# A change to a kernel

A Trainium2 kernel in raw Bass. Each change is traced through the code before it is run; then its result is given, and at the end why.

## The inputs

From the reference program:

~~~python
D_MODEL = 1024
BATCH = 1
SEQ = 512
DEPTH = 1
CHUNK = 64
N_META = 16
Q_BLOCK = 128
HEAD_DIM = 64
N_HEADS_FOX = 8
N_HEADS_SB = 8
WIDTH_FOX = N_HEADS_FOX * HEAD_DIM
WIDTH_SB = N_HEADS_SB * HEAD_DIM
D_FF = 2816
CONV_WIDTH = 3
EPS = 1e-6
SPLIT_SIZES = (WIDTH_FOX, WIDTH_FOX, WIDTH_FOX, N_HEADS_FOX,
               WIDTH_SB, WIDTH_SB, WIDTH_SB, D_MODEL, D_MODEL)
PROJ_WIDTH = sum(SPLIT_SIZES)
SPLIT_POINTS = tuple(sum(SPLIT_SIZES[:i + 1]) for i in range(len(SPLIT_SIZES) - 1))
PLE_DIM = 256
GLA_HEADS = 4
GLA_DK = 128
GLA_DV = 256
GLA_LOWRANK = 16
GLA_TAU = 16.0
GLA_CHUNK = 64
DSA_HEADS = 8
DSA_LATENT = 128
IDX_HEADS = 8
IDX_DIM = 64
TOPK_MAX = 256
REL_BUCKETS = 32
REL_MAX_DIST = 128
IN_SIZES = (
    GLA_HEADS * GLA_DK,
    GLA_HEADS * GLA_DK,
    GLA_HEADS * GLA_DV,
    GLA_HEADS * GLA_DV,
    GLA_LOWRANK,
    DSA_HEADS * DSA_LATENT,
    DSA_LATENT,
    IDX_HEADS * IDX_DIM,
    IDX_DIM,
    IDX_HEADS,
    2 * D_MODEL,
)
def setup_inputs(seed=0):
    out = dict(first_inputs(seed))
    for name, value in second_inputs(seed + 1).items():
        if name != "x":
            out[name + "_2"] = value
    return out
def setup_inputs(seed=0):
    import zlib
    import numpy as np
    out = dict(_drawn_inputs(seed))
    spreads = {}
    factors = {'conv_b': 3.174,
     'ffn1_norm_2': 4.269,
     'mix_norm_2': 2.676,
     'gla_alpha_b_2': 7.122,
     'gla_out_norm_2': 6.235,
     'ckv_norm_2': 8.0,
     'ffn2_norm_2': 5.075,
     'ple_norm_2': 8.0}
    for name, (base, spread) in spreads.items():
        noise = np.random.default_rng([zlib.crc32(name.encode()), seed]).standard_normal(out[name].shape)
        drawn = base * np.exp(spread * noise) if base else spread * noise
        out[name] = __import__('jax').numpy.asarray(drawn.astype(out[name].dtype))
    for name, factor in factors.items():
        out[name] = (out[name] * factor).astype(out[name].dtype)
    return out
~~~

## The kernel

This version passes the check below. Parts that the changes do not touch are left out, as marked.

~~~python
import math
from contextlib import ExitStack
import numpy as np
import concourse.bass as bass
from concourse import mybir
F32 = mybir.dt.float32
F32R = mybir.dt.float32r
I32 = mybir.dt.int32
ALU = mybir.AluOpType
ACT = mybir.ActivationFunctionType
AX = mybir.AxisListType
P = 128
D = 1024
KC = D // P
META = 16
SEQ = 512
T1 = SEQ + META
HALF = T1 // 2
BANK = 512
FF = 2816
FC = FF // P
# ... lines 22 to 30 left out
U_WOUT = U_O + 4
U_UP = U_WOUT + 4
U_DOWN = U_UP + FC
U_END1 = U_DOWN + FC // 2
U_F1I = U_END1
U_F1O = U_F1I + FC
U_GQK = U_F1O + FC // 2
U_GV = U_GQK + 4
U_SPC = U_GV + 4
U_GR = U_SPC + 2
U_MG1 = U_GR + 4
U_GLAO = U_MG1 + 4
U_IQ = U_GLAO + 4
U_DQ = U_IQ + 2
U_MG2 = U_DQ + 4
U_DSAO = U_MG2 + 4
U_MIXO = U_DSAO + 4
U_F2I = U_MIXO + 4
U_F2O = U_F2I + FC
U_PLEG = U_F2O + FC // 2
U_PLEP = U_PLEG + 4
U_END = U_PLEP + 1
(G_PRE, G_MIX, G_FFN, G_POST, G_F1, G_MIX2, G_GLA, G_F2, G_PLE, G_FIN) = range(0, 80, 8)
# ... lines 54 to 58 left out
C_N = C_BF + 1
class Count:
    def __init__(self, eng, sem):
        self.eng, self.sem, self.n, self.turn = eng, sem, 0, 0
# ... lines 63 to 66 left out
    def wait(self, value=None):
        self.eng.wait_ge(self.sem, self.turn + (self.n if value is None else value))
    def enter(self, turns_done, per_turn):
        self.first, self.per = self.n, per_turn
        self.turn = turns_done * per_turn
    def leave(self, turns):
        assert self.n == self.first + self.per
        self.n, self.turn = self.first + self.per * turns, 0
# ... lines 75 to 94 left out
def layout(v):
    w = v["w_in"][0]
    units = std_units(w, run_of(0, 8)) + row_units(w, 1024)
# ... lines 98 to 126 left out
             v["ffn2_norm_2"][0], v["ple_norm_2"][0], v["final_norm_2"]]
    cvec = np.concatenate([columns(a) for a in gains] + [columns(v["ckv_norm_2"][0]), columns(v["gla_alpha_b_2"][0])]
                          + [columns(v["conv_w"][0][t]) for t in range(3)] + [columns(v["conv_b"][0]), bf], axis=1)
# ... lines 130 to 136 stand in the diff
    with ExitStack() as ctx:
        signals = {}
        def sig(name):
            if name not in signals:
                signals[name] = ctx.enter_context(nc.semaphore(name))
            return signals[name]
        place = {"at": 16512}
        def at(name, shape, dt=F32, offset=None):
            size = int(np.prod(shape[1:])) * 4
            if offset is None:
                offset = place["at"]
                place["at"] += (size + 31) // 32 * 32
            return nc.alloc_sbuf_tensor_at(name, list(shape), dt, offset=offset)
# ... lines 150 to 153 left out
        x_at = place["at"]
        xhi = at("xhi", [P, KC, T1], F32R)
        xlo = at("xlo", [P, KC, T1], F32R)
        arena = place["at"]
        place["at"] += 2 * FC * SEQ * 4
        ident = at("ident", [P, P])
        masks_at = place["at"]
        masks = at("masks", [P, 3 * P + META])
        cv = at("cv", [P, C_N])
# ... lines 163 to 166 left out
        temp = place["at"]
# ... lines 168 to 173 left out
        one_col = small[:, 0:1]
# ... lines 175 to 181 left out
        def bank(i, n=1):
            return ps[:, i * BANK:(i + n) * BANK]
# ... lines 184 to 214 left out
        sb_l = [at(f"sb_l{i}", [P, BANK], offset=att + 2048 * i) for i in range(2)]
        sb_p = [at(f"sb_p{i}", [P, BANK], offset=att + 4096 + 2048 * i) for i in range(2)]
        sb_a = [at(f"sb_a{i}", [P, BANK], offset=att + 8192 + 2048 * i) for i in range(2)]
# ... lines 218 to 224 stand in the diff
        root = [at(f"root{i}", [P, T1], offset=temp + 4 * T1 * (5 + i)) for i in range(3)]
        hhi = at("hhi", [P, FC, SEQ], F32R, offset=arena)
        hlo = at("hlo", [P, FC, SEQ], F32R, offset=arena + 4 * FC * SEQ)
# ... lines 228 to 233 stand in the diff
        gqk = at("gqk", [P, 8, SEQ], offset=arena)
        gvt = at("gvt", [P, 4, D], offset=arena + 16384)
# ... lines 236 to 270 left out
        dl = [at(f"dl{i}", [P, SEQ], offset=temp + 2048 * i) for i in range(3)]
        dpt = [at(f"dpt{i}", [P, SEQ], offset=temp + 6144 + 2048 * i) for i in range(2)]
        dst_ = at("dst", [P, 3, 32], offset=temp + 10240)
# ... lines 274 to 280 stand in the diff
        iwt = per[:, 0:32]
        m8 = per[:, 32:40]
# ... lines 283 to 287 left out
        DI = [(j, hd) for j in range(4) for hd in range(8)]
        ND = len(DI)
# ... lines 290 to 357 left out
        def pair(ap):
            return ap.rearrange("p (c n) -> p c n", c=2)
        def norm_places(n):
            T, at_ = NORMS[n]
            if T == T1:
# ... lines 363 to 373 stand in the diff
            sp.dma_start(cv[:], cvec).then_inc(sig("gains_in"), 16)
            for q in range(4):
# ... lines 376 to 416 left out
        def _(act):
            step = Count(act, sig("act_step"))
            norms, roots = [1], [1]
            def weights_hi(b, pair, first=False):
                act.wait_ge(sig(f"raw_ready{b}"), pair * 16 + 16 * b)
                if not first:
                    act.wait_ge(sig("unit_done"), pair * 2 + (b - 1))
                nc.scalar.copy(whi[b][:], raw[b][:]).then_inc(sig("hi_done"), 1)
            def hi_of(u):
                if u < n_units:
                    weights_hi(u % 2, u // 2, u < 2)
            def rsqrt_of(total, share):
                n = roots[0]
                roots[0] += 1
                y = root[n % 2][:, 0:total.shape[-1]]
                nc.scalar.activation(y, total, ACT.Ln, bias=eps_col, scale=share).then_inc(sig("log_done"), 1)
                act.wait_ge(sig("log_done"), n + 1)
                nc.scalar.activation(y, y, ACT.Exp, scale=-0.5).then_inc(sig("root_done"), 1)
# ... lines 435 to 441 stand in the diff
                    dst = sq[k % 2]
                    if n in BY_PE:
                        if k >= 2:
                            act.wait_ge(sig("sq_used"), 7 * BY_PE.index(n) + k - 1)
                    elif k == 0:
                        dst = sq_sum
                    elif k >= 3:
                        act.wait_ge(sig("sq_added"), 7 * BY_ADDING.index(n) + k - 2)
                    nc.scalar.activation(dst[:, 0:T], view(k), ACT.Square).then_inc(sig("sq_done"), 1)
                if late is not None:
                    hi_of(late)
# ... lines 453 to 464 stand in the diff
            act.dma_start(fw0[:], fw).then_inc(sig("fw_in"), 16)
            act.dma_start(ident[:], ident_c).then_inc(sig("ident_in"), 16)
# ... lines 467 to 595 left out
            for m in range(8):
# ... lines 597 to 600 left out
                for c in (m, 8 + m):
                    nc.scalar.activation(gates[:, c, :], gates[:, c, :], ACT.Sigmoid).then_inc(sig("gate_on"), 1)
                act.wait_ge(sig("y_sum"), m + 1)
                nc.scalar.copy(yhi[:, m, :], yt[2 * (m % 2)][:]).then_inc(sig("y_hi"), 1)
            for u in range(U_WOUT, U_UP - 1):
# ... lines 606 to 612 stand in the diff
                act.wait_ge(sig("gate_ready"), i + (done + 1))
                if not first:
                    act.wait_ge(sig("prod"), i + done)
                return func(i)
            def conv_gate(i):
                nc.scalar.activation(gact[:], cg[:], ACT.Gelu_apprx_tanh).then_inc(sig("gate_act"), 1)
            def hidden_hi(i, unit0, done):
                b = (unit0 + 1) % 2
                weights_hi(b, i + ((unit0 + 1 - b) // 2 + 1))
                act.wait_ge(sig("prod"), i + (done + 1))
                nc.scalar.copy(hhi[:, bass.ds(i * 2, 2), :], cvl[:]).then_inc(sig("hid_hi"), 1)
            hidden_act(0, True, U_UP, 0, conv_gate)
            hidden_hi(0, U_UP, 0)
            with act.Fori(1, FC // 2) as i:
                hidden_act(i, False, U_UP, 0, conv_gate)
# ... lines 628 to 655 stand in the diff
            act.dma_start(relb[:], rel_bias).then_inc(sig("aux_in"), 16)
# ... lines 657 to 663 stand in the diff
                    act.wait_ge(sig("evac2"), u - U_GQK)
            def side_out(u0, c, dst, src, func, scale=1.0):
                if c % 2 == 0:
                    act.wait_ge(sig("side_half"), (0 if u0 == U_GR else 4) + c // 2 + 1)
                    nc.scalar.activation(dst, src, func, scale=scale).then_inc(sig("side_out"), 1)
# ... lines 669 to 772 left out
            for n in range(ND + 3):
# ... lines 774 to 784 left out
                                         accum_out=dst_[:, 1, n:n + 1]).then_inc(sig("da_exp"), 1)
                m = n - 3
# ... lines 787 to 816 stand in the diff
                if k >= 3:
                    act.wait_ge(sig("sq_added"), 7 * BY_ADDING.index(8) + k - 2)
                nc.scalar.activation(sq[k % 2][:, 0:SEQ] if k else sq_sum[:, 0:SEQ], hview(k), ACT.Square
                                     ).then_inc(sig("sq_done"), 1)
# ... lines 821 to 830 left out
        def _(dve):
            step = Count(dve, sig("dve_step"))
            norms, roots = [1], [1]
            vec = nc.vector
            def add_square(n, k):
                T, _ = NORMS[n]
                dve.wait_ge(sig("sq_done"), 8 * n + k + 1)
                if k >= 2:
                    dve.wait_ge(sig("sq_added"), 7 * BY_ADDING.index(n) + k - 1)
                vec.tensor_tensor(sq_sum[:, 0:T], sq_sum[:, 0:T], sq[k % 2][:, 0:T], ALU.add
                                  ).then_inc(sig("sq_added"), 1)
            def refined(total, share, done=None):
# ... lines 843 to 853 left out
                if done is not None:
                    ins.then_inc(sig(done), 1)
                    dve.wait_ge(sig(done), 1)
# ... lines 857 to 859 left out
                return y
            def norm():
# ... lines 862 to 868 stand in the diff
                        if k >= 3:
                            dve.wait_ge(sig("x_ready"), base + k - 2)
                        vec.scalar_tensor_tensor(out=nt[k % 3][:, 0:T], in0=view(k),
                                                 scalar=cv[:, gain + k:gain + k + 1], in1=scale,
# ... lines 873 to 882 stand in the diff
                        if k >= 3:
                            dve.wait_ge(sig("res_ready"), base + k - 2)
                        step.up(vec.scalar_tensor_tensor(out=nt[k % 3][:, 0:T], in0=mix[:, k, 0:T],
                                                         scalar=cv[:, gain + k:gain + k + 1], in1=scale,
                                                         op0=ALU.mult, op1=ALU.mult))
                    if k >= 1:
                        step.wait(step.n - (1 if k < KC else 0))
# ... lines 890 to 895 stand in the diff
            dve.wait_ge(sig("gains_in"), 16)
            for k in range(KC):
                dve.wait_ge(sig("xhi_ready"), k + 1)
                vec.scalar_tensor_tensor(out=xlo[:, k, :], in0=h[:, k, :], scalar=cv[:, G_PRE + k:G_PRE + k + 1],
                                         in1=xhi[:, k, :].bitcast(F32), op0=ALU.mult, op1=ALU.subtract
                                         ).then_inc(sig("x_ready"), 1)
# ... lines 902 to 1127 left out
                vec.tensor_tensor(cvl[:], cvl[:], gact[:], ALU.mult).then_inc(sig("prod"), 1)
# ... lines 1129 to 1136 left out
            step.leave(FC // 2 - 1)
            for m in range(KC):
                if m < KC - 1:
# ... lines 1140 to 1162 stand in the diff
                                      hhi[:, bass.ds(i * 2, 2), :].bitcast(F32), ALU.subtract
                                      ).then_inc(sig("hid_lo"), 1)
                one(0, True)
                with dve.Fori(1, FC // 2) as i:
                    one(i, False)
                for m in range(KC):
                    if m < KC - 1:
                        dve.wait_ge(sig("down_done"), (KC - 1) * layer + m + 1)
                    else:
# ... lines 1172 to 1183 stand in the diff
                    dve.wait_ge(sig("evac2"), u - U_GQK)
                src = pair(bank(2 * (u % 2), 2)) if src is None else src
                if scale is None:
# ... lines 1187 to 1198 left out
            first, second = bank(2 * (u % 2)), bank(2 * (u % 2) + 1)
# ... lines 1200 to 1202 left out
            first, second = bank(2 * (u % 2)), bank(2 * (u % 2) + 1)
# ... lines 1204 to 1211 left out
            scale = refined(bank(1), 1.0 / P)
# ... lines 1213 to 1293 left out
            for k in range(9):
                if k < 8:
                    if k % 2 == 0:
                        scale = refined(bank(4 + k // 2), 1.0 / 256)
# ... lines 1298 to 1317 left out
                vec.tensor_tensor(gc, gc, pair(bank(2 * (u % 2), 2)), ALU.mult).then_inc(sig("evac2"), 1)
# ... lines 1319 to 1348 left out
            for n in range(ND + 3):
# ... lines 1350 to 1370 left out
                m = n - 3
                if 0 <= m < ND:
# ... lines 1373 to 1379 stand in the diff
                dve.wait_ge(sig("unit_done"), u + 1)
                dve.wait_ge(sig("evac2"), u - U_GQK)
# ... lines 1382 to 1387 left out
                vec.tensor_tensor(tc_[:], tc_[:], g1[:, 2 * c:2 * c + 2, :], ALU.add).then_inc(sig("my_ready"), 1)
                dve.wait_ge(sig("my_hi"), c + 1)
                vec.tensor_tensor(myl[:, 2 * c:2 * c + 2, :], tc_[:], myh[:, 2 * c:2 * c + 2, :].bitcast(F32),
                                  ALU.subtract).then_inc(sig("my_lo"), 1)
            for c in range(4):
                u = U_MIXO + c
# ... lines 1394 to 1410 stand in the diff
                else:
                    dve.wait_ge(sig("unit_done"), U_PLEP + 1)
                step.up(vec.tensor_tensor(sgp[:, m, :], sgp[:, m, :], bank(m), ALU.mult))
                step.wait()
                vec.tensor_tensor(hview(m), hview(m), sgp[:, m, :], ALU.add).then_inc(sig("ple_added"), 1)
            scale = refined(bank(4)[:, 0:4], 1.0 / D, "out_scale")
# ... lines 1417 to 1421 left out
        def _(pe):
            mm = nc.tensor.matmul
            norms = [1]
            def tile_products(slot, tile, places, xh, xl, first, last):
                cols = slice(tile * P, (tile + 1) * P)
                for p_, (w, xx) in enumerate(((whi, xh), (whi, xl), (wlo, xh))):
                    for dst, tok in places:
                        ins = mm(dst, w[slot][:, cols], xx(tok), start=first and p_ == 0, stop=last and p_ == 2,
                                 skip_group_check=True)
                return ins
            def places_of(b, c, T):
                if T == T1:
# ... lines 1434 to 1447 stand in the diff
            def norm():
                n = norms[0]
                norms[0] += 1
                T, _ = NORMS[n]
# ... lines 1452 to 1459 stand in the diff
                    pe.wait_ge(sig("sq_done"), 8 * n + k + 1)
                    for tok in parts:
                        ins = mm(total[:, tok], one_col.to_broadcast([P, P]), sq[k % 2][:, tok],
                                 start=(k == 0), stop=(k == KC - 1))
                    ins.then_inc(sig("sq_used" if k < KC - 1 else "total_done"), 1)
# ... lines 1465 to 1470 left out
            def v_tile(u0, j, k, banks):
                w = (u0 + k // 4) % 2
                cols, tok = slice((k % 4) * BANK, (k % 4 + 1) * BANK), v_tokens(j)
# ... lines 1474 to 1616 left out
            for n in range(SB_STEPS):
# ... lines 1618 to 1659 left out
                if m >= 0:
# ... lines 1661 to 1670 left out
                    else:
                        for x_, (head, i, _) in enumerate(SBI[m]):
                            col = 0 if x_ == 0 else BANK - P * (i + 1)
                            to = P * x_
# ... lines 1675 to 1711 left out
            norm()
            def up_pair(i, unit0, T, done, first=False, x_base=None):
# ... lines 1714 to 1735 stand in the diff
                        if freed is not None:
                            pe.wait_ge(sig(freed), pairs - (1 if freed == "hid_hi" else 0))
# ... lines 1738 to 1765 left out
            with pe.Fori(1, FC // 2) as i:
                up_pair(i, U_UP, T1, 0)
# ... lines 1768 to 1782 stand in the diff
                    pe.wait_ge(sig("lo_done"), i + (u0 + 1))
                    if wait_out:
                        pe.wait_ge(sig("evac2"), i + (u0 - 1 - U_GQK))
                    unit(b, SEQ, xh, xl, base, x_sig=x_sig)
                peel = 2 if x_base is not None else 0
                for q in range(peel):
                    one((u0 + q) % 2, q, False, x_base if q == 0 else None)
# ... lines 1790 to 1796 stand in the diff
            mm(bank(5)[0:8, 0:P], relb[:], bucket[:, BANK:BANK + P], start=True, stop=True
               ).then_inc(sig("brow_done"), 1)
            pe.wait_ge(sig("evac2"), U_GR - U_GQK)
# ... lines 1800 to 1820 left out
            def side_left(u0, c):
                if c % 2:
                    pe.wait_ge(sig("evac2"), u0 + c // 2 + 1 - U_GQK)
                else:
                    pe.wait_ge(sig("side_out"), (0 if u0 == U_GR else 4) + c // 2 + 1)
            def side_tiles(u0, first, last, bank_of, before):
                for t in range(first, last):
                    u, c, k = u0 + t // UT, t // KC, t % KC
                    if t % UT == 0:
                        pe.wait_ge(sig("lo_done"), u + 1)
# ... lines 1831 to 1837 stand in the diff
                side_tiles(U_GR, first, last, gr_bank, lambda c: c - 1 if c >= 3 else None)
            pe.wait_ge(sig("iw_ready"), 1)
            gr_tiles(0, UT)
            pe.wait_ge(sig("decay_x"), 1)
            for q in range(1, NG + 4):
# ... lines 1843 to 1872 left out
                if 0 <= m < NG and GI[m][1] == 8:
# ... lines 1874 to 1878 left out
                    d, xs = sd[hd % 2], sx[hd % 2]
# ... lines 1880 to 1893 left out
            for i in range(4):
                u = U_MG1 + i
                pe.wait_ge(sig("lo_done"), u + 1)
                if i == 2:
                    pe.wait_ge(sig("gy_ready"), 7)
# ... lines 1899 to 1910 stand in the diff
            pe.wait_ge(sig("evac2"), U_DQ - U_GQK)
            for m in range(24):
# ... lines 1913 to 1925 left out
            for n in range(ND + 3):
# ... lines 1927 to 1948 left out
                if 0 <= m < ND:
                    j, hd = DI[m]
                    pe.wait_ge(sig("da_pt"), m + 1)
                    if m >= 2:
                        pe.wait_ge(sig("da_lo"), m - 1)
                    for b in range(j + 1):
                        ins = mm(bank(6 + m % 2)[:, 0:P], ckvt[:, b, :], dpt[m % 2][:, b * P:(b + 1) * P],
# ... lines 1956 to 1982 stand in the diff
                                        lambda tok: phi[:, kk, tok], lambda tok: plo[:, kk, tok], kk == 0, kk == 1)
                ins.then_inc(sig("ple_done" if m < KC - 1 else "unit_done"), 1)
            def turn(j, k):
# ... lines 1986 to 2006 left out
def shape_constants():
    r, c = np.arange(P)[:, None], np.arange(P)[None, :]
    q = np.arange(META)[None, :]
    late = r - (P - META)
# ... lines 2011 to 2022 left out
    return np.eye(P, dtype=np.float32), masks.astype(np.float32), packed, onehot
# ... lines 2024 to 2042 left out
~~~

## The check

Each version is built for the chip and then run in the instruction-level simulator with its race detector on. The run must end, and the outputs must be finite and agree with the reference within bounds. A version can fail by a data race, a semaphore race, a deadlock, NaN or inf, wrong values, a read of memory that it has not written, or a refusal by the build. The simulator fills memory that was never written with NaN and refuses most reads of bytes that still belong to an earlier tile. The race detector takes semaphore waits and drains, with what follows from them, as order. Queue order serves between TensorE's matmuls and transposes, except in the row-tile case below; on another engine it does not order a compute instruction's write after an earlier compute instruction's read, whatever the distance. It also counts as data races, when nothing orders them, two engines on one PSUM bank and 32-partition quadrant, reads included; two matmuls from different row tiles of one tiling mode into one bank and quadrant; and two Pool instructions in which different Q7 cores both read or both write the same 16 partitions, the cores being counted from each operand's start partition. A wait on an engine's compute instruction covers its earlier compute instructions. Most reads of SBUF or PSUM bytes last written under another tensor's name are refused, padding included.

## Change 1, to the kernel above

~~~diff
--- before.py
+++ after.py
@@ -130,7 +130,8 @@
     ident, masks, gmask, onehot = shape_constants()
     fw = np.concatenate([fw, np.tile(masks[0:META, P:P + META], (8, 1))], axis=1)
     return {"wstream": stream, "h0": h0, "fw": fw, "cvec": cvec,
-            "alpha_w": v["gla_alpha_w_2"][0], "rel_bias": v["rel_bias_2"], "p2": v["p_2"],
+            "alpha_w": v["gla_alpha_w_2"][0], "rel_bias": v["rel_bias_2"],
+            "p2": np.ascontiguousarray(v["p_2"][0, 0].T.reshape(2, P, SEQ).transpose(1, 0, 2)),
             "ident_c": ident, "masks_c": masks, "gmask_c": gmask, "onehot_c": onehot}
 def build(nc, wstream, h0, fw, cvec, alpha_w, rel_bias, p2, ident_c, masks_c, gmask_c, onehot_c, out):
     n_units = wstream.shape[0]
@@ -218,7 +219,9 @@
         yhi, ylo = xhi, xlo
         mix1 = at("mix1", [P, KC, T1], offset=arena)
         yt = [at(f"yt{i}", [P, T1], offset=temp + 4 * T1 * i) for i in range(4)]
-        mix = at("mix", [P, KC, T1], offset=x_at)
+        mix = at("mix", [P, KC, SEQ], offset=x_at)
+        x2hi = at("x2hi", [P, KC, SEQ], F32R, offset=x_at)
+        x2lo = at("x2lo", [P, KC, SEQ], F32R, offset=x_at + 4 * KC * SEQ)
         sq = [at(f"sq{i}", [P, T1], offset=temp + 4 * T1 * i) for i in range(2)]
         nt = [at(f"nt{i}", [P, T1], offset=temp + 4 * T1 * (2 + i)) for i in range(3)]
         sq_sum = at("sq_sum", [P, T1], offset=temp + 4 * T1 * 8)
@@ -228,6 +231,8 @@
         cg = at("cg", [P, 2, SEQ], offset=temp)
         gact = at("gact", [P, 2, SEQ], offset=temp + 4096)
         cvl = at("cvl", [P, 2, SEQ], offset=temp + 8192)
+        fold = at("fold", [P, SEQ], offset=temp + 12672)
+        sqa = at("sqa", [P, KC, SEQ], offset=arena + 24576)
         fin = at("fin", [P, KC, SEQ], offset=arena)
         outb = [at(f"outb{i}", [P, D], offset=arena + 4 * KC * SEQ + 4096 * i) for i in range(4)]
         assert room >= 19008, room
@@ -274,7 +279,7 @@
         myh = at("myh", [P, 8, SEQ], F32R, offset=arena + 49152)
         myl = at("myl", [P, 8, SEQ], F32R, offset=arena + 65536)
         dt_ = [at(f"dt{i}", [P, 2, SEQ], offset=temp + 4096 * i) for i in range(2)]
-        pin = at("pin", [P, 4, 256], offset=arena + 16384)
+        pin = at("pin", [P, 2, SEQ], offset=arena + 16384)
         phi = at("phi", [P, 2, SEQ], F32R, offset=arena + 20480)
         plo = at("plo", [P, 2, SEQ], F32R, offset=arena + 24576)
         sgp = at("sgp", [P, 8, SEQ], offset=arena + 32768)
@@ -363,11 +368,12 @@
                 scale = regions[:, at_, LO:LO + T1]
                 return scale, [slice(0, HALF), slice(HALF, T1)]
             return bank(at_), [slice(0, SEQ)]
-        up0, f1, g2_, pl = U_UP % 2, U_F1I % 2, U_GQK % 2, U_PLEG % 2
+        up0, f1, g2_, f2 = U_UP % 2, U_F1I % 2, U_GQK % 2, U_F2I % 2
         NORMS = [(T1, 2), (T1, 2 * up0), (T1, 2 * (1 - up0)), (SEQ, 2 * (1 - f1)), (SEQ, 2 * (1 - f1) + 1),
-                 (SEQ, 2 * (1 - g2_)), (SEQ, 4), (SEQ, 2 * (1 - pl))]
-        BY_PE = [2, 4]
-        BY_ADDING = [1, 3, 5, 6, 7, 8]
+                 (SEQ, 2 * (1 - g2_)), (SEQ, 2 * (1 - f2) + 1), (SEQ, 6)]
+        BY_PE = [2]
+        BY_ADDING = [1, 3, 4, 5, 6, 7, 8]
+        FOLDED = [4, 6, 7]
         block = ctx.enter_context(nc.Block())
         @block.sync
         def _(sp):
@@ -435,7 +441,7 @@
             def squares(view, T, wait_source, late=None):
                 n = norms[0]
                 norms[0] += 1
-                if n not in (2, 4):
+                if n != 2:
                     nc.scalar.preload_act_table_set("natural_log_exp_and_others")
                 for k in range(KC):
                     wait_source(k)
@@ -453,12 +459,20 @@
                 act.wait_ge(sig("total_done"), n + 1)
                 total, _ = norm_places(n)
                 rsqrt_of(total, 1.0 / D)
-            def split_x(base, T, late=None):
+            def split_x(turn, x, T):
                 for k in range(KC):
-                    if k == KC // 2 and late is not None:
-                        hi_of(late)
-                    act.wait_ge(sig("nt_ready"), base - KC + k + 1)
-                    nc.scalar.copy(xhi[:, k, 0:T], nt[k % 3][:, 0:T]).then_inc(sig("xhi_ready"), 1)
+                    act.wait_ge(sig("nt_ready"), turn * KC + k + 1)
+                    nc.scalar.copy(x[:, k, 0:T], nt[k % 3][:, 0:T]).then_inc(sig("xhi_ready"), 1)
+            def raw_x(gain, source, before):
+                for k in range(KC):
+                    act.wait_ge(sig(source), before(k))
+                    nc.scalar.activation(x2hi[:, k, :], hview(k), ACT.Copy, scale=cv[:, gain + k:gain + k + 1]
+                                         ).then_inc(sig("xhi_ready"), 1)
+                    nc.scalar.activation(sqa[:, k, :], hview(k), ACT.Square).then_inc(sig("sq_done"), 1)
+            def folded_root(n):
+                norms[0] += 1
+                act.wait_ge(sig("total_done"), n + 1)
+                rsqrt_of(norm_places(n)[0], 1.0 / D)
             for q in range(4):
                 act.dma_start(raw[0][:, q * BANK:(q + 1) * BANK], wstream[0][:, q * BANK:(q + 1) * BANK]
                               ).then_inc(sig(f"first_in{q}"), 16)
@@ -606,7 +620,7 @@
                 hi_of(u + 2)
             squares(lambda k: mix1[:, k, :], T1, lambda k: act.wait_ge(sig("mix_ready"), k // 2 + 1), U_UP + 1)
             squares(lambda k: h[:, k, :], T1, lambda k: act.wait_ge(sig("res_ready"), k + 1))
-            split_x(8, T1)
+            split_x(0, xhi, T1)
             def hidden_act(i, first, unit0, done, func):
                 b = unit0 % 2
                 weights_hi(b, i + ((unit0 - b) // 2 + 1))
@@ -628,28 +642,26 @@
                 hidden_hi(i, U_UP, 0)
             for u in range(U_DOWN, U_END1 - 1):
                 hi_of(u + 2)
-            squares(lambda k: mix[:, k, 0:SEQ], SEQ, lambda k: act.wait_ge(sig("down_evac"), k + 1), U_END1 + 1)
+            squares(lambda k: mix[:, k, :], SEQ, lambda k: act.wait_ge(sig("down_evac"), k + 1), U_END1 + 1)
             hview = lambda k: h[:, k, META:T1]
-            squares(hview, SEQ, lambda k: act.wait_ge(sig("res_ready"), KC + k + 1))
-            split_x(2 * KC, SEQ)
-            def swiglu(unit0, layer):
+            raw_x(G_F1, "res_ready", lambda k: KC + k + 1)
+            def swiglu(unit0, layer, n):
                 done = layer * (FC // 2)
-                b = unit0 % 2
                 def silu(i):
-                    nc.scalar.activation(gact[:], pair(bank(2 * b, 2)), ACT.Silu).then_inc(sig("gate_act"), 1)
-                def one(i, first):
-                    weights_hi(b, i + ((unit0 - b) // 2 + 1))
-                    act.wait_ge(sig("unit_done"), i * 2 + (unit0 + 1))
-                    if not first:
-                        act.wait_ge(sig("prod"), i + done)
-                    silu(i)
+                    nc.scalar.activation(gact[:], cg[:], ACT.Silu).then_inc(sig("gate_act"), 1)
+                hi_of(unit0 + 2)
+                hi_of(unit0 + 3)
+                folded_root(n)
+                act.wait_ge(sig("gate_ready"), done + 1)
+                silu(0)
+                act.wait_ge(sig("prod"), done + 1)
+                nc.scalar.copy(hhi[:, 0:2, :], cvl[:]).then_inc(sig("hid_hi"), 1)
+                with act.Fori(1, FC // 2) as i:
+                    hidden_act(i, False, unit0, done, silu)
                     hidden_hi(i, unit0, done)
-                one(0, True)
-                with act.Fori(1, FC // 2) as i:
-                    one(i, False)
                 for u in range(unit0 + FC, unit0 + FC + FC // 2 - 1):
                     hi_of(u + 2)
-            swiglu(U_F1I, 1)
+            swiglu(U_F1I, 1, 4)
             squares(hview, SEQ, lambda k: act.wait_ge(sig("down_evac"), KC + k + 1), U_GQK + 1)
             act.wait_ge(sig("unit_done"), U_GQK)
             act.dma_start(bucket[:], onehot_c).then_inc(sig("aux_in"), 16)
@@ -657,7 +669,7 @@
             act.dma_start(aw[:], alpha_w).then_inc(sig("aux_in"), 16)
             act.dma_start(ga_m[:].bitcast(mybir.dt.int32), gmask_c[:, 0:P]).then_inc(sig("aux_in"), 16)
             act.dma_start(gb_m[:].bitcast(mybir.dt.int32), gmask_c[:, P:7 * P // 4]).then_inc(sig("aux_in"), 16)
-            split_x(3 * KC, SEQ)
+            split_x(1, x2hi, SEQ)
             def in_order(u):
                 act.wait_ge(sig("unit_done"), u + 1)
                 if u > U_GQK:
@@ -787,30 +799,30 @@
                 if 0 <= m < ND:
                     j, hd = DI[m]
                     act.wait_ge(sig("da_o"), m + 1)
-                    nc.scalar.copy(xhi[:, hd, j * P:(j + 1) * P], bank(6 + m % 2)[:, 0:P]).then_inc(sig("da_hi"), 1)
+                    nc.scalar.copy(x2hi[:, hd, j * P:(j + 1) * P], bank(6 + m % 2)[:, 0:P]).then_inc(sig("da_hi"), 1)
             for u in range(U_DSAO, U_F2I - 1):
                 hi_of(u + 2)
                 if u < U_MIXO:
                     i = u - U_DSAO
                     act.wait_ge(sig("my_ready"), i + 1)
                     nc.scalar.copy(myh[:, 2 * i:2 * i + 2, :], dt_[i % 2][:]).then_inc(sig("my_hi"), 1)
-            squares(hview, SEQ, lambda k: act.wait_ge(sig("evac2"), U_MIXO - U_GQK + k // 2 + 1),
-                    U_F2I + 1)
-            split_x(4 * KC, SEQ)
-            swiglu(U_F2I, 2)
-            squares(hview, SEQ, lambda k: act.wait_ge(sig("down_evac"), 2 * KC + k + 1), U_PLEG + 1)
-            act.wait_ge(sig("unit_done"), U_PLEG)
-            act.dma_start(pin[:], p2[0, 0].rearrange("(j p) n -> p j n", p=P)).then_inc(sig("p_in"), 16)
-            split_x(5 * KC, SEQ)
-            for k in range(2):
-                act.wait_ge(sig("p_turned"), k + 1)
-                nc.scalar.copy(phi[:, k, :], bank(4 + k)).then_inc(sig("p_hi"), 1)
+            nc.scalar.preload_act_table_set("natural_log_exp_and_others")
+            raw_x(G_F2, "evac2", lambda k: U_MIXO - U_GQK + k // 2 + 1)
+            hi_of(U_F2I + 1)
+            swiglu(U_F2I, 2, 6)
+            nc.scalar.preload_act_table_set("natural_log_exp_and_others")
+            raw_x(G_PLE, "down_evac", lambda k: 2 * KC + k + 1)
+            hi_of(U_PLEG + 1)
+            act.dma_start(pin[:], p2).then_inc(sig("p_in"), 16)
+            folded_root(7)
+            act.wait_ge(sig("p_in"), 16)
+            nc.scalar.copy(phi[:], pin[:]).then_inc(sig("p_hi"), 1)
             for u in range(U_PLEG, U_PLEP):
                 hi_of(u + 2)
                 i = u - U_PLEG
-                act.wait_ge(sig("unit_done"), u + 1)
-                nc.scalar.activation(sgp[:, 2 * i:2 * i + 2, :], pair(bank(2 * (u % 2), 2)), ACT.Sigmoid
-                                     ).then_inc(sig("pg_evac"), 1)
+                act.wait_ge(sig("pg_ready"), i + 1)
+                sg = sgp[:, 2 * i:2 * i + 2, :]
+                nc.scalar.activation(sg, sg, ACT.Sigmoid).then_inc(sig("pg_evac"), 1)
             nc.scalar.preload_act_table_set("natural_log_exp_and_others")
             for k in range(KC):
                 act.wait_ge(sig("ple_added"), k + 1)
@@ -862,7 +874,25 @@
                 total, _ = norm_places(norms[0])
                 norms[0] += 1
                 return refined(total, 1.0 / D)
-            def make_x(view, gain, T, base):
+            def raw_low(gain, k, base):
+                dve.wait_ge(sig("xhi_ready"), base + k + 1)
+                vec.scalar_tensor_tensor(out=x2lo[:, k, :], in0=hview(k), scalar=cv[:, gain + k:gain + k + 1],
+                                         in1=x2hi[:, k, :].bitcast(F32), op0=ALU.mult, op1=ALU.subtract
+                                         ).then_inc(sig("x_ready"), 1)
+            def folded_norm(n):
+                done = 7 * BY_ADDING.index(n)
+                for k in range(1, KC):
+                    dve.wait_ge(sig("sq_done"), 8 * n + k + 1)
+                    if k >= 2:
+                        dve.wait_ge(sig("sq_added"), done + k - 1)
+                    vec.tensor_tensor(sqa[:, 0, :], sqa[:, 0, :], sqa[:, k, :], ALU.add).then_inc(sig("sq_added"), 1)
+                y = norm()
+                vec.tensor_copy(fold[:], y).then_inc(sig("fold_ready"), 1)
+                dve.wait_ge(sig("fold_ready"), FOLDED.index(n) + 1)
+            def by_fold(dst, src):
+                scale = fold[:].rearrange("p (a n) -> p a n", a=1).to_broadcast([P, 2, SEQ])
+                return vec.tensor_tensor(dst, pair(src), scale, ALU.mult)
+            def make_x(view, gain, T, base, xh=xhi, xl=xlo):
                 scale = norm()
                 for k in range(KC + 1):
                     if k < KC:
@@ -873,10 +903,10 @@
                                                  op0=ALU.mult, op1=ALU.mult).then_inc(sig("nt_ready"), 1)
                     if k >= 1:
                         dve.wait_ge(sig("xhi_ready"), base + k)
-                        vec.tensor_tensor(xlo[:, k - 1, 0:T], nt[(k - 1) % 3][:, 0:T],
-                                          xhi[:, k - 1, 0:T].bitcast(F32), ALU.subtract
+                        vec.tensor_tensor(xl[:, k - 1, 0:T], nt[(k - 1) % 3][:, 0:T],
+                                          xh[:, k - 1, 0:T].bitcast(F32), ALU.subtract
                                           ).then_inc(sig("x_ready"), 1)
-            def add_normed(gain, T, first_token, base, mix=mix):
+            def add_normed(gain, T, first_token, base, mix, low=None):
                 scale = norm()
                 for k in range(KC + 1):
                     if k < KC:
@@ -890,6 +920,11 @@
                         hk = h[:, k - 1, first_token:first_token + T]
                         vec.tensor_tensor(hk, hk, nt[(k - 1) % 3][:, 0:T], ALU.add
                                           ).then_inc(sig("res_ready"), 1)
+                    if low is not None and k >= 2:
+                        low(k - 2)
+                if low is not None:
+                    low(KC - 1)
+            hview = lambda k: h[:, k, META:T1]
             step.up(vec.memset(small[:, 0:1], 1.0))
             step.up(vec.memset(small[:, 1:2], -1.0))
             vec.memset(small[:, 2:3], EPS).then_inc(sig("cols_ready"), 1)
@@ -1140,23 +1175,27 @@
                     dve.wait_ge(sig("down_done"), m + 1)
                 else:
                     dve.wait_ge(sig("unit_done"), U_END1)
-                vec.tensor_copy(mix[:, m, 0:SEQ], bank(m)).then_inc(sig("down_evac"), 1)
+                vec.tensor_copy(mix[:, m, :], bank(m)).then_inc(sig("down_evac"), 1)
                 if m >= 2:
                     add_square(3, m - 1)
             add_square(3, KC - 1)
             dve.wait_ge(sig("down_evac"), KC)
-            add_normed(G_POST, SEQ, META, KC)
-            hview = lambda k: h[:, k, META:T1]
-            dve.wait_ge(sig("res_ready"), 2 * KC)
-            make_x(hview, G_F1, SEQ, 2 * KC)
+            add_normed(G_POST, SEQ, META, KC, mix, lambda k: raw_low(G_F1, k, 2 * KC))
+            folded_norm(4)
             def swiglu(unit0, layer):
                 done = layer * (FC // 2)
-                b = 1 - unit0 % 2
                 def one(i, first):
+                    gate, value = (2, 3) if first else (unit0 % 2, 1 - unit0 % 2)
+                    dve.wait_ge(sig("unit_done"), i * 2 + (unit0 + 1))
+                    if not first:
+                        dve.wait_ge(sig("gate_act"), i + done)
+                    by_fold(cg[:], bank(2 * gate, 2)).then_inc(sig("gate_ready"), 1)
                     dve.wait_ge(sig("unit_done"), i * 2 + (unit0 + 2))
                     dve.wait_ge(sig("hid_lo"), i + done)
+                    by_fold(cvl[:], bank(2 * value, 2)).then_inc(sig("val_ready"), 1)
+                    dve.wait_ge(sig("val_ready"), i + (done + 1))
                     dve.wait_ge(sig("gate_act"), i + (done + 1))
-                    vec.tensor_tensor(cvl[:], gact[:], pair(bank(2 * b, 2)), ALU.mult).then_inc(sig("prod"), 1)
+                    vec.tensor_tensor(cvl[:], cvl[:], gact[:], ALU.mult).then_inc(sig("prod"), 1)
                     dve.wait_ge(sig("prod"), i + (done + 1))
                     dve.wait_ge(sig("hid_hi"), i + (done + 1))
                     vec.tensor_tensor(hlo[:, bass.ds(i * 2, 2), :], cvl[:],
@@ -1172,12 +1211,17 @@
                         dve.wait_ge(sig("unit_done"), unit0 + FC + FC // 2)
                     vec.scalar_tensor_tensor(out=hview(m), in0=bank(m), scalar=0.5, in1=hview(m),
                                              op0=ALU.mult, op1=ALU.add).then_inc(sig("down_evac"), 1)
-                    if m >= 2:
-                        add_square(3 + 2 * layer, m - 1)
-                add_square(3 + 2 * layer, KC - 1)
+                    if layer == 2 and m >= 1:
+                        raw_low(G_PLE, m - 1, 5 * KC)
+                    elif layer == 1 and m >= 2:
+                        add_square(5, m - 1)
+                if layer == 2:
+                    raw_low(G_PLE, KC - 1, 5 * KC)
+                else:
+                    add_square(5, KC - 1)
                 dve.wait_ge(sig("down_evac"), KC * (layer + 1))
             swiglu(U_F1I, 1)
-            make_x(hview, G_MIX2, SEQ, 3 * KC)
+            make_x(hview, G_MIX2, SEQ, 3 * KC, x2hi, x2lo)
             def out_of(u, dst, scale=None, src=None, last=True):
                 dve.wait_ge(sig("unit_done"), u + 1)
                 if u > U_GQK:
@@ -1373,7 +1417,7 @@
                     j, hd = DI[m]
                     dve.wait_ge(sig("da_hi"), m + 1)
                     xs = slice(j * P, (j + 1) * P)
-                    vec.tensor_tensor(xlo[:, hd, xs], bank(6 + m % 2)[:, 0:P], xhi[:, hd, xs].bitcast(F32),
+                    vec.tensor_tensor(x2lo[:, hd, xs], bank(6 + m % 2)[:, 0:P], x2hi[:, hd, xs].bitcast(F32),
                                       ALU.subtract).then_inc(sig("da_lo"), 1)
             for c in range(4):
                 u = U_DSAO + c
@@ -1394,17 +1438,20 @@
                 hc = h[:, 2 * c:2 * c + 2, META:T1]
                 dve.wait_ge(sig("unit_done"), u + 1)
                 vec.tensor_tensor(hc, hc, pair(bank(2 * (u % 2), 2)), ALU.add).then_inc(sig("evac2"), 1)
-                for k in range(1, KC):
-                    if c == (2 if k < 6 else 3):
-                        add_square(6, k)
-            dve.wait_ge(sig("evac2"), U_F2I - U_GQK)
-            make_x(hview, G_F2, SEQ, 4 * KC)
+                dve.wait_ge(sig("evac2"), u - U_GQK + 1)
+                for k in (2 * c, 2 * c + 1):
+                    raw_low(G_F2, k, 4 * KC)
+            folded_norm(6)
             swiglu(U_F2I, 2)
-            make_x(hview, G_PLE, SEQ, 5 * KC)
-            for k in range(2):
-                dve.wait_ge(sig("p_hi"), k + 1)
-                vec.tensor_tensor(plo[:, k, :], bank(4 + k), phi[:, k, :].bitcast(F32), ALU.subtract
-                                  ).then_inc(sig("p_lo"), 1)
+            folded_norm(7)
+            for i in range(4):
+                u = U_PLEG + i
+                dve.wait_ge(sig("unit_done"), u + 1)
+                by_fold(sgp[:, 2 * i:2 * i + 2, :], bank(2 * (u % 2), 2)).then_inc(sig("pg_ready"), 1)
+                if i == 0:
+                    dve.wait_ge(sig("p_hi"), 1)
+                    vec.tensor_tensor(plo[:], pin[:], phi[:].bitcast(F32), ALU.subtract).then_inc(sig("p_lo"), 1)
+            dve.wait_ge(sig("pg_evac"), 4)
             for m in range(KC):
                 if m < KC - 1:
                     dve.wait_ge(sig("ple_done"), m + 1)
@@ -1434,14 +1481,14 @@
                     r = regions[:, 2 * b + c, :]
                     return [(r[:, LO:BANK], slice(0, HALF)), (r[:, BANK:BANK + HALF], slice(HALF, T1))]
                 return [(bank(2 * b + c), slice(0, SEQ))]
-            def unit(b, T, xh, xl, x_base=None, chunks=2, x_sig="x_ready"):
+            def unit(b, T, xh, xl, x_base=None, chunks=2, x_sig="x_ready", to=None):
                 order = [(c, k) for c in range(chunks) for k in range(KC)]
                 if x_base is not None:
                     order = [(c, k) for k in range(KC) for c in range(2)]
                 for c, k in order:
                     if x_base is not None and c == 0:
                         pe.wait_ge(sig(x_sig), x_base + k + 1)
-                    ins = tile_products(b, 2 * k + c, places_of(b, c, T),
+                    ins = tile_products(b, 2 * k + c, places_of(b if to is None else to, c, T),
                                         lambda tok: xh[:, k, tok], lambda tok: xl[:, k, tok],
                                         k == 0, k == KC - 1)
                 ins.then_inc(sig("unit_done"), 1)
@@ -1452,8 +1499,9 @@
                 total, parts = norm_places(n)
                 if n in BY_ADDING:
                     pe.wait_ge(sig("sq_added"), 7 * (BY_ADDING.index(n) + 1))
+                    src = sqa[:, 0, :] if n in FOLDED else sq_sum
                     for tok in parts:
-                        ins = mm(total[:, tok], one_col.to_broadcast([P, P]), sq_sum[:, tok], start=True, stop=True)
+                        ins = mm(total[:, tok], one_col.to_broadcast([P, P]), src[:, tok], start=True, stop=True)
                     ins.then_inc(sig("total_done"), 1)
                     return
                 for k in range(KC):
@@ -1714,22 +1762,35 @@
                 b = unit0 % 2
                 pe.wait_ge(sig("lo_done"), i * 2 + (unit0 + 1))
                 if not first:
-                    pe.wait_ge(sig("gate_ready" if T == T1 else "gate_act"), i + done)
+                    pe.wait_ge(sig("gate_ready"), i + done)
                 unit(b, T, xhi, xlo, x_base)
                 pe.wait_ge(sig("lo_done"), i * 2 + (unit0 + 2))
                 if not first:
-                    pe.wait_ge(sig("val_ready" if T == T1 else "prod"), i + done)
+                    pe.wait_ge(sig("val_ready"), i + done)
                 else:
                     pe.wait_ge(sig("x_ready"), x_base + KC)
                 unit(1 - b, T, xhi, xlo)
+            def raw_pair(unit0, x_base, order):
+                b, seen = unit0 % 2, set()
+                for q, k in order:
+                    if ("unit", q) not in seen:
+                        pe.wait_ge(sig("lo_done"), unit0 + q + 1)
+                    if k not in seen:
+                        pe.wait_ge(sig("x_ready"), x_base + k + 1)
+                    seen |= {("unit", q), k}
+                    for c in range(2):
+                        ins = tile_products((b + q) % 2, 2 * k + c, places_of(2 + q, c, SEQ), lambda tok: x2hi[:, k, tok],
+                                            lambda tok: x2lo[:, k, tok], k == 0, k == KC - 1)
+                    if k == KC - 1:
+                        ins.then_inc(sig("unit_done"), 1)
             def down(unit0, layer):
                 pairs, up_b = (layer + 1) * (FC // 2), (unit0 - FC) % 2
                 if layer == 0:
                     free = [(range(4 * up_b, 4 * up_b + 4), "gate_ready"),
                             (range(4 - 4 * up_b, 8 - 4 * up_b), "val_ready")]
                 else:
-                    free = [(range(4, 8), "hid_hi"), (range(2 * up_b, 2 * up_b + 2), "gate_act"),
-                            (range(2 - 2 * up_b, 4 - 2 * up_b), "prod")]
+                    free = [(range(4, 8), "hid_hi"), (range(2 * up_b, 2 * up_b + 2), "gate_ready"),
+                            (range(2 - 2 * up_b, 4 - 2 * up_b), "val_ready")]
                 all_free = [(range(KC), None)]
                 def two(b, j, first, last):
                     for m, freed in [(m, f) for banks, f in (free if first else all_free) for m in banks]:
@@ -1768,15 +1829,28 @@
             down(U_DOWN, 0)
             pe.wait_ge(sig("down_evac"), 4)
             norm()
-            norm()
-            def swiglu(unit0, layer):
-                done = layer * (FC // 2)
-                up_pair(0, unit0, SEQ, done, True, KC * (layer + 1 if layer == 1 else 4))
-                with pe.Fori(1, FC // 2) as i:
-                    up_pair(i, unit0, SEQ, done)
+            pe.wait_ge(sig("down_evac"), KC)
+            def swiglu(unit0, layer, order):
+                done, b = layer * (FC // 2), unit0 % 2
+                def units_of_pair(i, after):
+                    pe.wait_ge(sig("lo_done"), i * 2 + (unit0 + 1))
+                    if after:
+                        pe.wait_ge(sig("gate_ready"), i + done)
+                    unit(b, SEQ, x2hi, x2lo)
+                    pe.wait_ge(sig("lo_done"), i * 2 + (unit0 + 2))
+                    if after:
+                        pe.wait_ge(sig("val_ready"), i + done)
+                    else:
+                        pe.wait_ge(sig("fold_ready"), layer)
+                    unit(1 - b, SEQ, x2hi, x2lo)
+                raw_pair(unit0, 2 * KC * layer, order)
+                norm()
+                units_of_pair(1, False)
+                with pe.Fori(2, FC // 2) as i:
+                    units_of_pair(i, True)
                 down(unit0 + FC, layer)
-                pe.wait_ge(sig("down_evac"), KC * layer + 4)
-            swiglu(U_F1I, 1)
+            swiglu(U_F1I, 1, [(q, k) for k in range(4) for q in range(2)] + [(q, k) for q in range(2) for k in range(4, KC)])
+            pe.wait_ge(sig("down_evac"), KC + 4)
             norm()
             def units(u0, n, xh, xl, x_base=None, x_sig="x_ready"):
                 def one(b, i, wait_out, base=None):
@@ -1790,7 +1864,7 @@
                 with pe.Fori(peel // 2, n // 2) as i:
                     for q in range(2):
                         one((u0 + q) % 2, i * 2 + q, True)
-            units(U_GQK, U_GR - U_GQK, xhi, xlo, 3 * KC)
+            units(U_GQK, U_GR - U_GQK, x2hi, x2lo, 3 * KC)
             pe.wait_ge(sig("aux_in"), 80)
             pe.wait_ge(sig("x_ready"), 4 * KC)
             mm(bank(4)[0:8], relb[:], bucket[:, 0:BANK], start=True, stop=True)
@@ -1831,7 +1905,7 @@
                     if k == 0 and before(c) is not None:
                         side_left(u0, before(c))
                     ins = tile_products(u % 2, 2 * k + c % 2, [(bank_of(c), slice(0, SEQ))],
-                                        lambda tok: xhi[:, k, tok], lambda tok: xlo[:, k, tok], k == 0, k == KC - 1)
+                                        lambda tok: x2hi[:, k, tok], lambda tok: x2lo[:, k, tok], k == 0, k == KC - 1)
                     if k == KC - 1:
                         ins.then_inc(sig("side_half" if c % 2 == 0 else "unit_done"), 1)
             def gr_tiles(first, last):
@@ -1899,12 +1973,12 @@
                 for c in range(2):
                     for k in range(KC):
                         ins = tile_products(u % 2, 2 * k + c, [(bank(2 * i + c), slice(0, SEQ))],
-                                            lambda tok: xhi[:, k, tok], lambda tok: xlo[:, k, tok],
+                                            lambda tok: x2hi[:, k, tok], lambda tok: x2lo[:, k, tok],
                                             k == 0, k == KC - 1)
                 ins.then_inc(sig("unit_done"), 1)
             pe.wait_ge(sig("gy_lo"), 8)
             units(U_GLAO, 4, gyh, gyl)
-            units(U_IQ, 2, xhi, xlo)
+            units(U_IQ, 2, x2hi, x2lo)
             def beside_indexer(c):
                 side_tiles(U_DQ, KC * c, KC * (c + 1), lambda c: bank(4 + c % 4), lambda c: c - 4 if c >= 4 else None)
             beside_indexer(0)
@@ -1956,27 +2030,23 @@
                                  start=(b == 0), stop=(b == j))
                     ins.then_inc(sig("da_o"), 1)
             pe.wait_ge(sig("da_max"), ND)
-            units(U_DSAO, 4, xhi, xlo, ND - KC, "da_lo")
+            units(U_DSAO, 4, x2hi, x2lo, ND - KC, "da_lo")
             pe.wait_ge(sig("my_lo"), 4)
             units(U_MIXO, 4, myh, myl)
+            swiglu(U_F2I, 2, [(q, k) for q in range(2) for k in range(KC)])
+            pe.wait_ge(sig("lo_done"), U_PLEG + 1)
+            pe.wait_ge(sig("down_evac"), 2 * KC + 4)
+            unit(U_PLEG % 2, SEQ, x2hi, x2lo, 5 * KC)
+            pe.wait_ge(sig("down_evac"), 3 * KC)
             norm()
-            swiglu(U_F2I, 2)
-            norm()
-            pe.wait_ge(sig("lo_done"), U_PLEG + 1)
-            unit(U_PLEG % 2, SEQ, xhi, xlo, 5 * KC)
-            pe.wait_ge(sig("p_in"), 16)
-            for k in range(2):
-                for j in range(4):
-                    ins = nc.tensor.transpose(bank(4 + k)[:, j * P:(j + 1) * P], pin[:, j, k * P:(k + 1) * P], ident[:])
-                ins.then_inc(sig("p_turned"), 1)
             for u in range(U_PLEG + 1, U_PLEP):
                 pe.wait_ge(sig("lo_done"), u + 1)
                 if u >= U_PLEG + 2:
-                    pe.wait_ge(sig("pg_evac"), u - U_PLEG - 1)
-                unit(u % 2, SEQ, xhi, xlo)
+                    pe.wait_ge(sig("pg_ready"), u - U_PLEG - 1)
+                unit(u % 2, SEQ, x2hi, x2lo)
             pe.wait_ge(sig("lo_done"), U_PLEP + 1)
-            pe.wait_ge(sig("pg_evac"), 4)
-            pe.wait_ge(sig("p_lo"), 2)
+            pe.wait_ge(sig("pg_ready"), 4)
+            pe.wait_ge(sig("p_lo"), 1)
             for m in range(KC):
                 for kk in range(2):
                     ins = tile_products(U_PLEP % 2, kk * KC + m, [(bank(m), slice(0, SEQ))],
~~~

### Trace

1. Hunks in order.
 - Host `p2` becomes [P, 2, SEQ].
 - `mix` shrinks to [P, KC, SEQ]. `x2hi` and `x2lo` are overlaid at `x_at`. `fold` sits at temp+12672 and `sqa` at arena+24576. `pin` is reshaped.
 - `NORMS`, `BY_PE`, `BY_ADDING` and `FOLDED` change.
 - ACT: `squares`, `split_x`, `raw_x`, `folded_root`, `swiglu`, DSA copies, PLE tail.
 - DVE: `raw_low`, `folded_norm`, `by_fold`, `make_x`, `add_normed`, `swiglu`, MIXO tail, PLE.
 - PE: `unit`, `norm`, `up_pair`, `raw_pair`, `down`, `swiglu`, tail; `x2hi/x2lo` replace `xhi/xlo` in the second half.

2. Host layout. The old code read `p2[0, 0]` as "(j p) n", 512 by 256. Now `.T.reshape(2, P, SEQ).transpose(1, 0, 2)` gives element [p, k, t] = feature 128k+p at token t. `phi[:, kk, tok]` needs exactly that. `pin` is 4096 bytes at arena+16384 and ends at 20480, where `phi` begins.

3. Counters, by totals. `xhi_ready`: 8 from the start, 16 after `split_x(0, xhi, T1)`, then 24 (F1), 32 (`split_x(1,...)`), 40 (F2), 48 (PLE). The DVE bases 2·KC=16, 24, 32, 40 are the starting values. `x_ready` runs the same way; `raw_pair` uses `2 * KC * layer` = 16 and 32, and PLEG uses 5·KC=40. `nt_ready` has only two `make_x` uses left: 0..8 and 8..16, matching `turn * KC`. `sq_done` still rises by 8 per norm, since `raw_x` raises it 8 times. `sq_added` goes 1,3,4,5,6,7,8 by sevens; n=6 starts at 28, n=7 at 35, n=8 at 42. `fold_ready` is 1, 2, 3, and PE waits `layer`, 1 or 2. These agree.

4. Does `x2hi` overwrite live `mix`? Both have offset `x_at` and row 2048k. ACT writes row k after `res_ready` reaches KC+k+1. That increment follows the DVE instruction that read `mix[:, k]`, through `step.wait`. ACT's own squares reads of `mix` precede it through `sq_done`, `total_done` and the root. `x2lo` begins at 16384, where `mix` ends. `raw_low(k-2)` runs after `res_ready` for k-1 was issued, so its wait on ACT can be met; the trips k=2 and k=8, then `low(7)`, cover rows 0, 6 and 7. Not a race, not a cycle.

5. `sqa` spans arena 24576..40960, which is `hhi` chunks 12..19. In layer 2, `raw_x(G_PLE, "down_evac", ...)` starts when the first m has been evacuated, while PE still reads `hhi` for later m. Which chunks? There are 11 down units, two chunks each, and the m outputs finish only in the last, which holds chunks 20 and 21, bytes 40960..45056. `sqa` stops at 40960, so the ranges just miss. The body of `two` is left out in part; this rests on its `down_done` ladder of one per m. In layer 1 the writes follow `res_ready`, after all of `down`.

 Later `hhi` writes of chunk 12 (i=6) come after ACT's `folded_root` wait on `total_done`, which covers the PE read of `sqa[:, 0, :]` and, through `sq_added`, the DVE adds. For F2, DSA data in the range precedes MIXO; MIXO itself reads `myh` from 49152 up.

6. `fold` at temp+12672 is exactly `root1` (4·528·6 = 12672). Roots count: n=4 is root 4, `root0`; n=6 follows one ckv and four GLA roots, so 11, `root1`; n=7 is 12, `root0`. For n=6 the copy is exactly in place, same start and length, which no port split disturbs. For n=4, `cvl` (8192..12288) later overwrites `root0`, but `dve.wait_ge(sig("fold_ready"), ...)` has completed the copy. The next ACT write to `root1` is n=5, after `total_done`, behind all DVE reads of `fold`. Does the tail of `refined` complete before the copy? Its last lines are left out; `make_x` consumes the same return at once.

7. `cg`, `gact`, `cvl`, middle trip i=5, layer 1, done=11. DVE writes `cg` after `gate_act` ≥ 16, so silu 4 has read it. ACT waits `gate_ready` ≥ 17 and `prod` ≥ 16 before writing `gact`. DVE writes `cvl` after `hid_lo` ≥ 16; the earlier `hid_hi` wait covers ACT's read. Then `val_ready` ≥ 17 and `gate_act` ≥ 17 come before the in-place product. Trip 0 uses values 11 and 12, and trip 10 reaches 22. Layer 0 already uses `gate_ready` and `val_ready` 11 times.

8. PSUM. `raw_pair` writes banks 4..7, c=0,1 each in its own bank, so no accumulation group shares a zero region. PE waited `down_evac` KC. The n=4 total lies in bank 1 or 3. Pair 1 then writes banks 0..3: the gate unit's half holds no total, and the value unit waits `fold_ready`, after both total readers. For i=2, `gate_ready` ≥ 13 covers pairs 0 and 1. `down` frees 4..7 by `hid_hi`, the others by `gate_ready` and `val_ready`, which are now the last PSUM readers. In layer 2, banks 4..7 were last DSA banks, behind `da_lo`; the n=6 total waits `sq_added` 35, after every MIXO evacuation.

9. Weights and cycles. `hi_of(unit0 + 2)` and `+3` wait for units unit0 and unit0+1, which `raw_pair` completes without ACT's later work. For i≥1 `hidden_act` prepares unit0+2i+2 and `hidden_hi` the next. Around MIXO: ACT reaches `raw_x` only after unit MIXO+2, which needs evacuation of MIXO+0; DVE raises `evac2` for c=0 before blocking in `raw_low`. MIXO+3 needs c=1, reached after rows 0 and 1. `hi_of(U_F2I + 1)` needs MIXO+3, already done. In `raw_pair` there no wait precedes its producer. No deadlock.

10. PLE tail. The `pin` DMA is issued after `down_evac` reached 24, so PE is finished with chunks 8 and 9. ACT waits `p_in`; DVE's read of `pin` is covered by `p_hi`. `plo` overlays `sqa[0..1]`, written after the n=7 root, hence after PE read it. The n=7 total in bank 6 waits `down_evac` 24; PLEP overwrites it after `pg_ready` 4. PE reuses gate banks by `pg_ready` u-PLEG-1, and `dve.wait_ge(sig("pg_evac"), 4)` covers the sigmoid in place. Removed `p_turned` has no remaining printed wait.

11. Operands. `by_fold` has one PSUM input and one SBUF broadcast; the Trainium skill allows one PSUM tensor input on VectorE. `ACT.Copy` takes a [P, 1] scale in SBUF; ACTIVATE permits scale pointers. The norm weight is per channel and the root per token, so folding after the product is the same function. `FOLDED` roots apply to gate, value and PLE gate alike. Any reader of `xhi` in left-out second-half lines cannot be seen; the printed ones are all renamed.

12. Weighing: nothing printed fails. The riskiest new access is ACT's `sqa` write during the last down unit, closed by its end at 40960, the start of chunk 20. The forecast is a pass, with residual doubt on the unseen lines.

Verdict before the run: it passes the check (chance of passing: 80 in 100).

### Result

The version passed the check. It also gave the right result on a Trainium2 chip.

## Why change 1 passed

A near version read memory that it had not written, or went out of bounds:

~~~text
RuntimeError: Attempt to read data for sbuf tensor xhi_56 (id: 13) accessed memory that's potentially conflicting with
  - x2hi_111 (line 150, 
~~~

From that version to this one:

~~~diff
--- before.py
+++ after.py
@@ -1979,5 +1979,5 @@
             pe.wait_ge(sig("gy_lo"), 8)
             units(U_GLAO, 4, gyh, gyl)
-            units(U_IQ, 2, xhi, xlo)
+            units(U_IQ, 2, x2hi, x2lo)
             def beside_indexer(c):
                 side_tiles(U_DQ, KC * c, KC * (c + 1), lambda c: bank(4 + c % 4), lambda c: c - 4 if c >= 4 else None)
~~~

The riskiest part is the renaming. `x2hi` is a second name over the bytes of `xhi` at `x_at`, with a different row pitch: SEQ columns against T1. From `raw_x(G_F1, ...)` on, ACT writes those bytes as `x2hi` and DVE writes `x2lo`, so every later reader must use the new names. The check states that most reads of SBUF or PSUM bytes last written under another tensor's name are refused.

The line that keeps it right is `units(U_IQ, 2, x2hi, x2lo)`. The near version had `units(U_IQ, 2, xhi, xlo)` there, and its run stopped on a read of "sbuf tensor xhi_56" conflicting with "x2hi_111". That one line is the only difference, so the message ties to it. Even without the name rule, the old name would fetch row k at pitch T1 from data laid at pitch SEQ, which is wrong data for k above 0 (not run on a chip).

The other printed second-half PE readers are renamed too: `units(U_GQK, ...)`, `side_tiles`, the U_MG1 loop, `units(U_DSAO, ...)`, `raw_pair`, `units_of_pair` and the PLEG units. `xlo` is renamed likewise: `x2lo` starts at x_at + 16384, inside the old `xhi` and 512 bytes before the start of the old `xlo`, whose bytes it mostly covers, so the old name `xlo` would fetch wrong data in every row.

The trace in hindsight. The forecast was right. The deciding check was step 11's last sentence, "the printed ones are all renamed", which is true but was given one line and no list; the near version shows it was the place to walk reader by reader. Step 12 instead named the `sqa` write as the riskiest access.

Recounted: `sqa` is 24576 + 16384 = 40960, chunk 20 starts at 20·2048 = 40960; root1 is at 4·528·6 = 12672; `sq_added` for n=7 starts at 35.

Steps 5, 6 and 11 rested on left-out lines: the rest of `two`, the end of `refined` with the root count between n=4 and n=6, and unseen readers of `xhi`. The pass settles them for the simulator's check; for the chip only a right result is reported.

To carry over. When a change lays a new tensor name with a different row pitch over an old tensor's bytes, list every later reader of the old name and check that each one was moved to the new name.
